# A change to a kernel

A Trainium2 kernel in Tile. Each change is traced through the code before it is run; then its result is given, and at the end why.

## The inputs

From the reference program:

~~~python
D_MODEL = 2048
BATCH = 1
SEQ = 256
DEPTH = 1
MEM_LEN = 256
XA_HEADS = 4
XA_HEAD_DIM = D_MODEL // XA_HEADS
MIX_WIDTH = D_MODEL
POOL_WIDTH = MIX_WIDTH // 2
POOL_WINDOWS = (2, 4, 8, 16)
POOL_GROUP = POOL_WIDTH // len(POOL_WINDOWS)
DN_HEAD_DIM = 128
DN_WIDTH = MIX_WIDTH - POOL_WIDTH
DN_HEADS = DN_WIDTH // DN_HEAD_DIM
DN_CONV = 4
DN_CHUNK = 64
IN_WIDTH = POOL_WIDTH + 4 * DN_WIDTH + 2 * DN_HEADS
D_FF = 256 * ((8 * D_MODEL // 3 + 255) // 256)
FFN_CONV = 3
EPS = 1e-6
kernel_name = "hybrid_pool_deltanet_memxattn_convglu"
_drawn_inputs = setup_inputs
def setup_inputs(seed: int = 0) -> dict:
    key = jax.random.key(seed)
    ks = jax.random.split(key, 32)
    f32 = jnp.float32
    def nrm(i, shape, scale):
        return jax.random.normal(ks[i], shape, f32) * scale
    def gain(i, shape):
        return 1.0 + 0.02 * jax.random.normal(ks[i], shape, f32)
    dt = jnp.exp(jax.random.uniform(ks[7], (DEPTH, DN_HEADS), f32) * (math.log(0.1) - math.log(0.001)) + math.log(0.001))
    return {
        "x": nrm(0, (BATCH, SEQ, D_MODEL), 1.0),
        "mem": nrm(1, (BATCH, MEM_LEN, D_MODEL), 1.0),
        "mix_norm_g": gain(2, (DEPTH, D_MODEL)),
        "w_in": nrm(3, (DEPTH, D_MODEL, IN_WIDTH), D_MODEL ** -0.5),
        "w_pool": nrm(4, (DEPTH, len(POOL_WINDOWS), POOL_GROUP, POOL_GROUP), POOL_GROUP ** -0.5),
        "pool_scale": gain(5, (DEPTH, POOL_WIDTH)),
        "dn_conv_w": nrm(6, (DEPTH, DN_CONV, 3 * DN_WIDTH), DN_CONV ** -0.5),
        "dn_a_log": jnp.log(jax.random.uniform(ks[8], (DEPTH, DN_HEADS), f32, 1.0, 16.0)),
        "dn_dt_bias": dt + jnp.log(-jnp.expm1(-dt)),
        "dn_norm_g": gain(9, (DEPTH, DN_HEAD_DIM)),
        "w_mix_out": nrm(10, (DEPTH, MIX_WIDTH, D_MODEL), MIX_WIDTH ** -0.5),
        "xa_norm_g": gain(11, (DEPTH, D_MODEL)),
        "mem_norm_g": gain(12, (D_MODEL,)),
        "w_xq": nrm(13, (DEPTH, D_MODEL, D_MODEL), D_MODEL ** -0.5),
        "w_xkv": nrm(14, (DEPTH, D_MODEL, 2 * D_MODEL), D_MODEL ** -0.5),
        "w_xo": nrm(15, (DEPTH, D_MODEL, D_MODEL), D_MODEL ** -0.5),
        "ffn_norm_g": gain(16, (DEPTH, D_MODEL)),
        "w_gate": nrm(17, (DEPTH, D_MODEL, D_FF), D_MODEL ** -0.5),
        "w_up": nrm(18, (DEPTH, D_MODEL, D_FF), D_MODEL ** -0.5),
        "ffn_conv_w": nrm(19, (DEPTH, FFN_CONV, D_FF), FFN_CONV ** -0.5),
        "ffn_conv_b": nrm(20, (DEPTH, D_FF), 0.01),
        "w_down": nrm(21, (DEPTH, D_FF, D_MODEL), D_FF ** -0.5),
        "final_norm_g": gain(22, (D_MODEL,)),
    }
def setup_inputs(seed=0):
    import zlib
    import numpy as np
    out = dict(_drawn_inputs(seed))
    spreads = {}
    factors = {'mix_norm_g': 3.383,
     'pool_scale': 5.008,
     'dn_norm_g': 6.902,
     'xa_norm_g': 8.0,
     'mem_norm_g': 8.0,
     'ffn_norm_g': 14.463,
     'ffn_conv_b': 39.477,
     'final_norm_g': 7.99}
    for name, (base, spread) in spreads.items():
        noise = np.random.default_rng([zlib.crc32(name.encode()), seed]).standard_normal(out[name].shape)
        drawn = base * np.exp(spread * noise) if base else spread * noise
        out[name] = __import__('jax').numpy.asarray(drawn.astype(out[name].dtype))
    for name, factor in factors.items():
        out[name] = (out[name] * factor).astype(out[name].dtype)
    return out
~~~

## The kernel

This version passes the check below. Parts that the changes do not touch are left out, as marked.

~~~python
from contextlib import ExitStack
import numpy as np
import concourse.bacc as bacc
import concourse.bass as bass
import concourse.tile as tile
from concourse import mybir
from concourse.bass_utils import run_bass_kernel_spmd
F32 = mybir.dt.float32
F32R = mybir.dt.float32r
AF = mybir.ActivationFunctionType
ALU = mybir.AluOpType
AX = mybir.AxisListType
NOSYNC = mybir.DependencyInfo(mybir.DependencyClass.NoSync, mybir.DependencyReason.DATA)
P = 128
D = 2048
T = 256
M = 256
KT = D // P
HEADS = 8
NFF = 44
EPS = 1e-6
PRM = {}
# ... lines 23 to 27 left out
NPRM = _n
CST = {}
# ... lines 30 to 33 left out
NCST = _n
def hybrid_trunk(ctx, tc, a, out):
    nc = tc.nc
    act, dve, pool, pe = nc.scalar, nc.vector, nc.gpsimd, nc.tensor
    per = ctx.enter_context(tc.tile_pool(name="per", bufs=1))
    pre = ExitStack()
    psg = pre.enter_context(tc.tile_pool(name="psg", bufs=3, space=bass.MemoryType.PSUM))
    psd = pre.enter_context(tc.tile_pool(name="psd", bufs=4, space=bass.MemoryType.PSUM))
    pss = pre.enter_context(tc.tile_pool(name="pss", bufs=1, space=bass.MemoryType.PSUM))
    st = pre.enter_context(tc.tile_pool(name="st", bufs=1, side="right"))
    small = [pss, "s", 1]
    def big(name, shape, dt):
        return per.tile(shape, dt, name=name, tag="big", bufs=3)
    def ev(name, n=T):
        return per.tile([P, n], F32, name=name, tag="ev", bufs=4)
    lanes = {}
    def job(lane, gen):
        lanes.setdefault(lane, []).append(gen)
    def advance(lane):
        while lanes.get(lane):
            try:
                next(lanes[lane][0])
                return
            except StopIteration:
                lanes[lane].pop(0)
    def pump(anchor):
        for lane in list(lanes):
            if lanes[lane]:
                with tc.issue_after(anchor.ins):
                    advance(lane)
    def drain(lane):
        while lanes.get(lane):
            advance(lane)
    prm = per.tile([P, NPRM], F32, name="prm")
    cst = per.tile([P, NCST], F32, name="cst")
    def pv(k, i=None, j=None):
        s, e = PRM[k]
        if i is None:
            return prm[:, s:e]
        return prm[:, s + i:s + (i + 1 if j is None else j)]
    def cv(k):
        s, e = CST[k]
        return cst[:, s:e]
    def split(hi, lo, src):
        act.copy(hi, src)
        return dve.tensor_tensor(lo, src, hi.bitcast(F32), ALU.subtract)
    def split_scaled(hi, lo, src, g):
        act.activation(hi, src, AF.Copy, scale=g)
        dve.scalar_tensor_tensor(lo, src, g, hi.bitcast(F32), ALU.mult, ALU.subtract)
    def load_raw(src, shape, name):
        r = st.tile(shape, F32, name=name, tag="raw", bufs=3)
        nc.sync.dma_start(r, src)
        return r
    last_split = [None]
    def wsplit(raw, n, name):
        shape = [P, n, raw.shape[2]]
        out_ = []
        for g in range(0, raw.shape[1], n):
            m = min(n, raw.shape[1] - g)
            hi = st.tile(shape, F32R, name=name + "h", tag="whi", bufs=4)
            lo = st.tile(shape, F32R, name=name + "l", tag="wlo", bufs=4)
            last_split[0] = split(hi[:, :m], lo[:, :m], raw[:, g:g + m])
            out_.append((hi, lo))
        return out_
    def unit(src, name, raw=None):
        if raw is None:
            raw = load_raw(src, [P, src.shape[1], P], name)
        gr = wsplit(raw, 8, name)
        return lambda k: (gr[k // 8][0][:, k % 8, :], gr[k // 8][1][:, k % 8, :])
    def gemm_part(ps, u, src, k0, n, tot):
        i = None
        for k in range(n):
# ... lines 106 to 117 left out
    def gemm(units, src, nks, name):
        ps = psg.tile([P, 512], F32, name=name, tag="g")
        k0 = 0
        for u, nk in zip(units, nks):
            gemm_part(ps, u, src, k0, nk, sum(nks))
            k0 += nk
        return ps
    def evac(ps, name):
        c = ev(name + "c")
        act.copy(c, ps[:, T:])
        o = ev(name + "m")
        dve.tensor_tensor(o, ps[:, :T], c, ALU.add)
        return o
    def colsum(ps, sqs):
        for t in range(2):
            for n, sq in enumerate(sqs):
                pe.matmul(ps[:, t:t + 1], sq[:, t * P:(t + 1) * P], cv("ones")[:, :1],
                          start=n == 0, stop=n == len(sqs) - 1)
    def rfinish(sums, r, rb, name):
        ms = per.tile([P, 2], F32, name=name + "ms")
        dve.tensor_scalar(ms, sums, 1.0 / D, EPS, ALU.mult, ALU.add)
        pool.tensor_tensor(r, ms, cv("half")[:, :2], ALU.pow)
# ... lines 140 to 143 left out
            dve.tensor_scalar(dg[:, t * P:(t + 1) * P], cv("ident"), r[:, t:t + 1], None, ALU.mult)
        yield
        pb = small[0].tile([P, 512], F32, name=name + "pb", tag=small[1], bufs=small[2])
        pe.matmul(pb[:, :T], cv("ones"), dg, start=True, stop=True)
        act.copy(rb, pb[:, :T])
    def rtiles(name, bcast=True):
        r = per.tile([P, 2], F32, name=name + "r")
        return r, per.tile([P, T], F32, name=name + "rb", tag="rb", bufs=2) if bcast else None
    def rnorm(sqs, name, bcast=True):
        r, rb = rtiles(name, bcast)
        def run():
            yield
            ps = small[0].tile([P, 512], F32, name=name + "ps", tag=small[1], bufs=small[2])
            colsum(ps, sqs)
            yield from rfinish(ps[:, :2], r, rb, name)
        return r, rb, run()
    with tc.tile_pool(name="dn", bufs=1, reuse_waits="tile") as dn:
        nc.sync.dma_start(prm, a["prm"])
        hT = big("hT", [P, KT, 2, T], F32R)
        xraw = [st.tile([P, 8, T], F32, name="xraw", tag="raw", bufs=3) for _ in range(2)]
        w0 = st.tile([P, KT, P], F32, name="w0", tag="raw", bufs=3)
        ba = dn.tile([P, KT, 16], F32, name="ba", tag="sq", bufs=1)
        def ld(dst, src, lo, hi):
            nc.sync.dma_start(dst[:, lo:hi], src[:, lo:hi])
        ld(xraw[0], a["xT"][0], 0, 2)
# ... lines 169 to 176 left out
        bah = dn.tile([P, KT, 16], F32R, name="bah", tag="C", bufs=2)
        bal = dn.tile([P, KT, 16], F32R, name="bal", tag="C", bufs=2)
        hsrc = lambda k: hT[:, k]
        bps = psg.tile([P, 512], F32, name="bps", tag="g")
        ps0 = psg.tile([P, 512], F32, name="in_k", tag="g")
        u0 = [None, None]
        def first(ps, kt, h, l):
            full = hT[:, kt].rearrange("p s t -> p (s t)")
            if kt == KT - 1:
                pe.matmul(ps[:, T:], l, hT[:, kt, 0, :], start=False, stop=False)
                pe.matmul(ps, h, full, start=False, stop=True)
            else:
                pe.matmul(ps, h, full, start=kt == 0, stop=False)
                pe.matmul(ps[:, T:], l, hT[:, kt, 0, :], start=False, stop=False)
        for c in range(4):
# ... lines 192 to 196 left out
            if c % 2 == 1:
                g = c // 2
                hi = st.tile([P, 8, P], F32R, name="w0h", tag="whi", bufs=4)
                lo = st.tile([P, 8, P], F32R, name="w0l", tag="wlo", bufs=4)
# ... lines 201 to 210 left out
        sm = lambda name: dn.tile([P, HEADS, 2], F32, name=name)
        beta, sbA, rsA, sbeA, negA = (sm(n) for n in ("beta", "sbA", "rsA", "sbeA", "negA"))
        fl = lambda t: t.rearrange("p h t -> p (h t)")
        eg = dn.tile([P, 2, HEADS, 2], F32, name="eg")
        egc, egs = eg[:, 0], eg[:, 1]
        Dm = [dn.tile([P, 4, P], F32, name=f"Dm{p}") for p in range(4)]
        last_exp = [None]
        def decays():
            bc = dn.tile([16, T], F32, name="bc", tag="xp", bufs=3)
# ... lines 220 to 222 left out
            lps = pss.tile([P, 512], F32, name="lps", tag="s")
            for t in range(2):
                pe.transpose(lps[:, t * 16:(t + 1) * 16], bc[:, t * P:(t + 1) * P], cv("ident")[0:16, 0:16])
            lg = dn.tile([P, 2, 16], F32, name="lg")
# ... lines 227 to 238 left out
            ea = dn.tile([P, 8], F32, name="ea")
# ... lines 240 to 258 left out
            mgr = dn.tile([P, P], F32R, name="mgr", tag="ktok", bufs=1)
# ... lines 260 to 262 left out
            gps = pss.tile([P, 512], F32, name="gps", tag="s")
# ... lines 264 to 267 left out
            for q in range(4):
                gm = dn.tile([P, 4, P], F32, name="gm", tag="sq", bufs=1)
                for i in range(4):
                    dve.tensor_scalar(gm[:, i, :], cv("mle"), ggf[:, q * 4 + i:q * 4 + i + 1], None, ALU.mult)
                gh, gl = (dn.tile([P, 4, P], F32R, name=n, tag="C", bufs=2) for n in ("gh", "gl"))
# ... lines 273 to 275 left out
                dps = psd.tile([P, 512], F32, name="dps", tag="d")
# ... lines 277 to 282 left out
        Yall = dn.tile([P, 16, P], F32, name="Yall")
        Y = [Yall[:, 4 * p:4 * p + 4] for p in range(4)]
        pool.memset(Yall, 0.0)
        kall = dn.tile([P, HEADS, T], F32, name="kall")
        pt = lambda name: psd.tile([P, 4, P], F32, name=name, tag="d")
        st4 = lambda name, tag=None, bufs=1: dn.tile([P, 4, P], F32, name=name, tag=tag or name, bufs=bufs)
        sm4 = lambda name: dn.tile([P, 4], F32, name=name, tag=name, bufs=2)
        junk = lambda: dn.tile([P, P], F32, name="junk", tag="vse", bufs=1)
        def conv_feature(ps, comp, h, dst, name):
            m = evac(ps, name)
            xp = dn.tile([P, T + 3], F32, name=name + "xp", tag="xp", bufs=3)
            pool.memset(xp[:, 0:3], 0.0)
            pool.tensor_tensor(xp[:, 3:], m, rxb, ALU.mult)
            base = (comp * HEADS + h) * 4
            act.activation(dst, xp[:, 0:T], AF.Copy, scale=pv("dn_conv", base))
            for k in range(1, 4):
                dve.scalar_tensor_tensor(dst, xp[:, k:k + T], pv("dn_conv", base + k), dst, ALU.mult, ALU.add)
        U = []
        def key_pair(p):
            if p % 2 == 0:
                U.append(dn.tile([P, 8, P], F32, name="U", tag="u4", bufs=2))
# ... lines 304 to 327 left out
            pool.tensor_tensor(fl(rsA)[:, c], kn, cv("half")[:, 8:12], ALU.pow)
            dve.tensor_tensor(fl(sbeA)[:, c], sb, fl(egs)[:, c], ALU.mult)
            yield
        scr = ctx.enter_context(tc.tile_pool(name="scr", bufs=1, space=bass.MemoryType.DRAM))
        inv_done = [False] * 4
        def inverses():
            us = scr.tile([P, 16, P], F32, name="us")
            for g in range(2):
                nc.sync.dma_start(us[:, g * 8:(g + 1) * 8, :], U[g])
            W = dn.tile([P, 16, 16], F32, name="W", tag="vse", bufs=1)
# ... lines 338 to 340 left out
            V = dn.tile([P, 16, 16], F32, name="V", tag="ktok", bufs=1)
            pool.memset(V, 0.0)
            pool.memset(V.rearrange("p r c -> p (r c)")[:, ::17], 1.0)
            for j in range(15):
                n, w = j + 1, 15 - j
                tmp = dn.tile([P, n, w], F32, name="tmp", tag="Zc", bufs=1)
# ... lines 347 to 349 left out
            vs_ = scr.tile([P, 16, 16], F32, name="vscr")
# ... lines 351 to 356 left out
            for p in range(4):
                u4 = U[p // 2][:, (p % 2) * 4:(p % 2) * 4 + 4]
                for l in range(2):
                    C = st4("C", "C", 2)
                    pool.tensor_tensor(C, u4, lvl[:, l].unsqueeze(1).to_broadcast([P, 4, P]), ALU.mult)
                    Z = st4("Z", "sq")
# ... lines 363 to 381 left out
                Zc = dn.tile([P, 4, 64], F32, name="Zc", tag="Zc", bufs=1)
                act.copy(Zc[0:64], zp[0:64, :, 0:64])
                yield
                qp = psd.tile([P, 4, 64], F32, name="qp6", tag="d")
# ... lines 386 to 389 left out
                pp_ = psd.tile([P, 4, 64], F32, name="pp6", tag="d")
# ... lines 391 to 394 left out
        def delta_pair(p, q2, v2, z2):
# ... lines 396 to 399 left out
            def more(n):
                if p == 3:
                    for _ in range(n):
                        yield
# ... lines 404 to 415 left out
            pool.tensor_tensor(sq_, qn, cv("half")[:, :4], ALU.pow)
# ... lines 417 to 425 left out
            R = st4("R")
            for j in range(4):
                act.activation(R[:, j], vps[:, j], AF.Copy, scale=rs[:, j:j + 1])
            kps = psd.tile([P, 512], F32, name="kps", tag="d")
            for i in range(2):
                pe.transpose(kps[:, i * P:(i + 1) * P], kp[:, i, 0:P], cv("ident"))
            kt_ = dn.tile([P, 2, P], F32, name="ktok", tag="ktok", bufs=1)
# ... lines 433 to 438 left out
            wps = psd.tile([P, 2, P], F32, name="wps", tag="d")
# ... lines 440 to 442 left out
            vse = dn.tile([P, 2, P], F32, name="vse", tag="vse", bufs=1)
# ... lines 444 to 449 left out
            sps = psd.tile([P, 2, P], F32, name="sps", tag="d")
            for i in range(2):
                pe.matmul(sps[:, i], kt_[:, i], vse[:, i], start=True, stop=True)
            S = dn.tile([P, 2, P], F32, name="S", tag="vse", bufs=1)
# ... lines 454 to 456 left out
            cps = psd.tile([P, 2, 2, P], F32, name="cps", tag="d")
# ... lines 458 to 460 left out
            qse = dn.tile([P, 2, P], F32, name="qse", tag="ktok", bufs=1)
# ... lines 462 to 468 left out
            w1 = psd.tile([P, 2, P], F32, name="w1", tag="d")
# ... lines 470 to 490 left out
            pool.tensor_tensor(f2, f1, cv("half")[:, :4], ALU.pow)
# ... lines 492 to 505 left out
        def pool_out(n, mx, wp):
            for _ in range(6 + n):
                yield
            for o_ in range(2):
                wu = lambda k: (wp[:, 0, k, o_ * P:(o_ + 1) * P], wp[:, 1, k, o_ * P:(o_ + 1) * P])
                ps = psd.tile([P, 512], F32, name="pool", tag="d")
# ... lines 512 to 518 left out
        def pool_group(n):
            wpr = load_raw(a["w_pool"][n], [P, 2, 256], "wp")
            wp = dn.tile([P, 2, 2, 256], F32R, name="wp", tag="u4", bufs=2)
            split(wp[:, 0], wp[:, 1], wpr)
            mx = [dn.tile([P, 2, T], F32R, name="mx", tag="C", bufs=2) for _ in range(2)]
            for c in range(2):
# ... lines 525 to 527 left out
                A = dn.tile([P, T + 16], F32, name="pA", tag="xp", bufs=3)
# ... lines 529 to 531 left out
                for l in range(n + 1):
                    s = 1 << l
                    lo = 2 * s - 1
                    B = dn.tile([P, T + 16], F32, name="pB", tag="xp", bufs=3)
# ... lines 536 to 540 left out
                m16 = dn.tile([P, 16], F32, name="m16", tag="m16", bufs=1)
# ... lines 542 to 547 left out
        def memory():
            mT = big("mT", [P, KT, 2, T], F32R)
            mbox.append(mT)
            msum = dn.tile([P, 2], F32, name="msum")
            for c in range(2):
# ... lines 553 to 565 left out
                ps = pss.tile([P, 512], F32, name="mps", tag="s")
# ... lines 567 to 583 left out
        for p in range(4):
            q2, v2, z2 = (dn.tile([P, 2, T], F32, name=n, tag=n, bufs=b) for n, b in (("q2", 2), ("v2", 1), ("z2", 2)))
# ... lines 586 to 590 left out
            for i in range(2):
                ps = gemm([unit(a["w_in"][32 + 2 * p + i], "wi")], hsrc, [KT], "in_z")
                m = evac(ps, "z")
                pool.tensor_tensor(z2[:, i, :], m, rxb, ALU.mult)
            if yT is None:
                yT = big("yT", [P, KT, 2, T], F32R)
            job("dp", delta_pair(p, q2, v2, z2))
            if p == 1:
                job("mem", memory())
        for n in range(4):
            pool_group(n)
        mT = mbox[0]
        KV = big("KV", [P, 2, 16, T], F32)
        Kt = KV[:, 0]
        Vt = KV[:, 1].rearrange("p a b -> p (a b)").rearrange("p (m d) -> p m d", m=2)
        for f in range(16):
            ps = gemm([unit(a["w_k"][f], "wk")], lambda k: mT[:, k], [KT], "kk")
            if f == 0:
                drain("mem")
            m = evac(ps, "k")
            pool.tensor_tensor(Kt[:, f, :], m, rmb, ALU.mult)
        for n in range(4):
            pvs = [psd.tile([P, 512], F32, name="pvs", tag="d") for _ in range(2)]
            for kg in range(4):
                raw = load_raw(a["w_v"][n, kg], [P, 4, 512], "wv")
                gr = wsplit(raw, 2, "wv")
                for k in range(4):
                    kt = kg * 4 + k
# ... lines 619 to 626 left out
            for m_ in range(2):
                act.activation(Vt[:, m_, n * 512:(n + 1) * 512], pvs[m_], AF.Copy, scale=rm[:, m_:m_ + 1])
        drain("dn")
        drain("dp")
        drain("pool")
    xp_ = ctx.enter_context(tc.tile_pool(name="xres", bufs=1, reuse_waits="tile"))
    xres = xp_.tile([P, KT, T], F32, name="xres")
    for c in range(2):
        nc.sync.dma_start(xres[:, c * 8:(c + 1) * 8, :], a["xT"][c])
    def residual(ps, f):
        first = dve.tensor_tensor(xres[:, f, :], ps[:, :T], xres[:, f, :], ALU.add)
        dve.tensor_tensor(xres[:, f, :], ps[:, T:], xres[:, f, :], ALU.add)
        return first
    def squared(f, sqa, name):
        if f == 0:
            act.activation(sqa, xres[:, f, :], AF.Square)
            return
        s = ev(name + "s")
        act.activation(s, xres[:, f, :], AF.Square)
        pool.tensor_tensor(sqa, sqa, s, ALU.add)
    def ssum(name, n=1):
        return [xp_.tile([P, T], F32, name=f"{name}{i}", tag=f"ssum{i}", bufs=1) for i in range(n)]
    sq2 = ssum("sq2")
    h2T = big("h2T", [P, KT, 2, T], F32R)
    for f in range(16):
        ps = gemm([unit(a["w_mix"][f], "wm")], lambda k: yT[:, k], [KT], "mix")
        residual(ps, f)
        squared(f, sq2[0], "mix")
        split_scaled(h2T[:, f, 0, :], h2T[:, f, 1, :], xres[:, f, :], pv("xa_g", f))
    r2, _, r2run = rnorm(sq2, "r2", False)
    job("r", r2run)
    JS, JP = (0,), (1, 2, 3)
    hps = []
    def scaled_rows(h, f, n):
        for i in range(n):
            act.activation(h[:, i, :], xres[:, f + i, :], AF.Copy, scale=pv("ffn_g", f + i))
        split(hps[0][:, 0, f:f + n], hps[0][:, 1, f:f + n], h)
    def stationary(f):
        if f == 0:
            hps.append(big("hP", [P, 2, KT, T], F32R))
            hps.append(big("hS", [P, 2, len(JS), 4, 2 * P], F32R))
        if f == 14:
            scaled_rows(hq.tile([P, 3, T], F32, name="hc", tag="hc", bufs=2), 12, 3)
# ... lines 670 to 672 left out
        h = hq.tile([P, 4, T], F32, name="hc", tag="hc", bufs=2)
        scaled_rows(h, f - 3, 4)
        if j not in JS:
            return
        a11, a12, a21, a22 = (h[:, k:k + 2, t * P:(t + 1) * P] for t in range(2) for k in (0, 2))
        ss = hq.tile([P, 4, 2, P], F32, name="ss", tag="ss", bufs=1)
        s5, s6, s7, s3 = (ss[:, w] for w in range(4))
        pool.tensor_tensor(s5, a21, a22, ALU.subtract)
        dve.tensor_tensor(s7, a11, a21, ALU.subtract)
        pool.tensor_tensor(s6, a11, s5, ALU.subtract)
        dve.tensor_tensor(s3, a12, s6, ALU.subtract)
        fl4 = ss.rearrange("p w k t -> p w (k t)")
        split(hps[1][:, 0, JS.index(j)], hps[1][:, 1, JS.index(j)], fl4)
    oT = big("oT", [P, KT, 2, T], F32R)
    with tc.tile_pool(name="xa", bufs=1, reuse_waits="tile") as xa:
        sc = xa.tile([P, 2], F32, name="sc")
        nsc = xa.tile([P, 2], F32, name="nsc")
        def attend(h, qh, ql):
            kf = Kt[:, h * 4:h * 4 + 4, :]
            kh, kl = (xa.tile([P, 4, M], F32R, name=n, tag=n, bufs=1) for n in ("kh", "kl"))
            split(kh, kl, kf)
            yield
            sps = psd.tile([P, 2, M], F32, name="scps", tag="d")
# ... lines 696 to 701 left out
            mxs = xa.tile([P, 2], F32, name="mxs", tag="mxs", bufs=2)
            dve.tensor_reduce(mxs, sps, AX.X, ALU.max)
            nb = xa.tile([P, 2], F32, name="nb", tag="nb", bufs=2)
            dve.tensor_tensor(nb, mxs, nsc, ALU.mult)
            e = xa.tile([P, 2, M], F32, name="e", tag="e", bufs=1)
            sums = xa.tile([P, 2], F32, name="sums", tag="sums", bufs=2)
            for t in range(2):
                act.activation(e[:, t], sps[:, t], AF.Exp, bias=nb[:, t:t + 1], scale=sc[:, t:t + 1],
                               accum_out=sums[:, t:t + 1])
            rsum = xa.tile([P, 2], F32, name="rsum", tag="rsum", bufs=2)
            dve.reciprocal(rsum, sums)
            for t in range(2):
                dve.tensor_scalar(e[:, t], e[:, t], rsum[:, t:t + 1], None, ALU.mult)
            vh, vl = (xa.tile([P, 2, 512], F32R, name=n, tag=n, bufs=1) for n in ("vh", "vl"))
            split(vh, vl, Vt[:, :, h * 512:(h + 1) * 512])
            yield
            yield
            tps = psd.tile([P, 2, T], F32, name="tps", tag="d")
# ... lines 720 to 722 left out
            ph, pl = (xa.tile([P, 2, T], F32R, name=n, tag=n, bufs=1) for n in ("ph", "pl"))
            split(ph, pl, tps)
            yield
            for d2 in range(2):
                ops = psd.tile([P, 2, T], F32, name="ops2", tag="d")
# ... lines 728 to 736 left out
        for h in range(4):
            qh, ql = (xa.tile([P, 4, T], F32R, name=n, tag=n, bufs=2) for n in ("qh", "ql"))
# ... lines 739 to 747 left out
        sq3 = ssum("sq3")
        osrc = lambda k: oT[:, k]
        head = []
        for f in range(3):
            u = unit(a["w_xo"][f], "wo")
            ps = psg.tile([P, 512], F32, name="xo", tag="g")
# ... lines 754 to 756 left out
        for f in range(3):
            u, ps = head[f]
            gemm_part(ps, lambda k: u(k + 12), osrc, 12, 4, KT)
            residual(ps, f)
            squared(f, sq3[0], "xo")
    hq = pre.enter_context(tc.tile_pool(name="hq", bufs=1, reuse_waits="tile"))
    for f in range(3):
        stationary(f)
    for f in range(3, 16):
        ps = gemm([unit(a["w_xo"][f], "wo")], osrc, [KT], "xo")
        added = residual(ps, f)
        if f < 15:
            squared(f, sq3[0], "xo")
            stationary(f)
    NB = NFF // 4
    hP, hS = hps
    pre.close()
    pm = ctx.enter_context(tc.tile_pool(name="pm", bufs=1, space=bass.MemoryType.PSUM, reuse_waits="tile"))
    small[:] = [pm, "t", 2]
    fp = ctx.enter_context(tc.tile_pool(name="ff", bufs=1, reuse_waits="tile"))
    ring = big("ring", [P, 8, 1024], F32)
    xspill = scr.tile([2, P, D], F32, name="xspill")
    aspill = scr.tile([NB, P, 4, T], F32, name="aspill")
    bank = lambda name: pm.tile([P, 512], F32, name=name, tag="m", bufs=6)
    turn = lambda name: pm.tile([P, 2, T], F32, name=name, tag="t", bufs=2)
    half = lambda t: slice(t * P, (t + 1) * P)
    def plain(t, k):
        return lambda j, i: (hP[:, 0, 4 * j + k + i, half(t)], hP[:, 1, 4 * j + k + i, half(t)])
    def mixed(w):
        return lambda j, i: (hS[:, 0, JS.index(j), w, half(i)], hS[:, 1, JS.index(j), w, half(i)])
    A11, A12, A21, A22 = (plain(t, k) for t in range(2) for k in (0, 2))
    S5, S6, S7, S3 = (mixed(w) for w in range(4))
    def product(ps, stat, j, w, first=False, last=False):
        for i in range(2):
            xh, xl = stat(j, i)
            wh, wl = w[0][:, i], w[1][:, i]
            pe.matmul(ps, xh, wh, start=first and i == 0, stop=False, skip_group_check=True)
            pe.matmul(ps, xh, wl, start=False, stop=False, skip_group_check=True)
            m = pe.matmul(ps, xl, wh, start=False, stop=last and i == 1, skip_group_check=True)
        pump(m)
    head_b = NB - 3
    acts = {}
    def rows_of_x():
        for q in range(8):
            t, n = q % 2, q // 2
            yield
            tp = pm.tile([P, 512], F32, name="xtp", tag="t", bufs=2)
            for i in range(4):
                pe.transpose(tp[:, half(i)], xres[:, 4 * n + i, half(t)], cv("ident"))
            xt = fp.tile([P, 512], F32, name="xt", tag="sg", bufs=2)
            act.copy(xt, tp)
            nc.sync.dma_start(xspill[t, :, n * 512:(n + 1) * 512], xt)
            yield
    def convolve(b, cg, cu):
        if b == head_b:
            ac = acts[b] = fp.tile([P, 4, 2, T], F32R, name="ac", tag="ac", bufs=1)
        else:
            af = acts[b] = fp.tile([P, 4, T], F32, name="af", tag="af", bufs=2)
        for p in range(2):
            yield
            gt, ut = turn("gt"), turn("ut")
            for ps, src in ((gt, cg), (ut, cu)):
                for i in range(2):
                    for t in range(2):
                        pe.transpose(ps[:, i, half(t)], src[t][:, half(2 * p + i)], cv("ident"))
            yield
            sg = fp.tile([P, 2, T], F32, name="sg", tag="sg", bufs=2)
            for i in range(2):
                f = 4 * b + 2 * p + i
                act.activation(sg[:, i], gt[:, i], AF.Identity, bias=pv("ffn_cb", f), scale=pv("ffn_cw", 3 * f + 2))
                for s in (1, 2):
                    dve.scalar_tensor_tensor(sg[:, i, s:], gt[:, i, :T - s], pv("ffn_cw", 3 * f + 2 - s), sg[:, i, s:],
                                             ALU.mult, ALU.add)
                yield
            act.activation(sg, sg, AF.Silu)
            yield
            s = slice(2 * p, 2 * p + 2)
            if b == head_b:
                dve.tensor_tensor(sg, ut, sg, ALU.mult)
                yield
                split(ac[:, s, 0], ac[:, s, 1], sg)
            else:
                dve.tensor_tensor(af[:, s], ut, sg, ALU.mult)
            yield
        if b < head_b:
            nc.sync.dma_start(aspill[b], af)
    raw = lambda b, j, w: fp.tile([P, 2, 512], F32, name="wr", tag="wr", bufs=6)
    def load(b, j, w):
        r = raw(b, j, w)
        nc.sync.dma_start(r, a["w_gu"][b, j, :, w])
        return r
    def last_row():
        squared(15, sq3[0], "xo")
        scaled_rows(fp.tile([P, 1, T], F32, name="h15", tag="sg", bufs=2), 15, 1)
        r3, _, run = rnorm(sq3, "r3", False)
        job("r", run)
        return r3
    def parts(src):
        h = fp.tile([P, 2, 512], F32R, name="wh", tag="wh", bufs=5)
        l = fp.tile([P, 2, 512], F32R, name="wl", tag="wl", bufs=5)
        cast[:] = [act.copy(h, src)]
        less[:] = [dve.tensor_tensor(l, src, h.bitcast(F32), ALU.subtract)]
        return h, l
    cast, less = [], []
    slot = [0]
    def sumtile():
        slot[0] += 1
        return ring[:, slot[0] % 8].rearrange("p (i c) -> p i c", i=2)
    def results():
        return [fp.tile([P, 512], F32, name=n, tag=n, bufs=1) for n in ("c11", "c12", "c21", "c22", "q1", "u2")]
    job("xr", rows_of_x())
    c11, c12, c21, c22, q1, u2 = results()
    for b in range(NB):
        b1, b3, b5, b6, b7 = (bank(n) for n in ("b1", "b3", "b5", "b6", "b7"))
        t2s, b21s = {}, {}
        for j in JS:
            f_, l_ = j == JS[0], j == JS[-1]
            b11, b22, b12 = load(b, j, 0), load(b, j, 2), load(b, j, 1)
            w11, w22 = parts(b11), parts(b22)
            if (b, j) == (0, 0):
                tc.add_manual_dep(added.ins, less[-1].ins.name, NOSYNC, reason="the last row's sums behind the first parts")
                with tc.issue_after(cast[-1].ins):
                    r3 = last_row()
            product(b1, A11, j, w11, first=f_)
            product(b3, S3, j, w22, first=f_)
            t1, t2, t3 = sumtile(), sumtile(), sumtile()
            dve.tensor_tensor(t1, b11, b12, ALU.add)
            product(b5, S5, j, parts(t1), first=f_, last=l_)
            dve.tensor_tensor(t2, t1, b22, ALU.add)
            product(b6, S6, j, parts(t2), first=f_, last=l_)
            dve.tensor_tensor(t3, b12, b22, ALU.add)
            product(b7, S7, j, parts(t3), first=f_)
            t2s[j] = t2
            b21s[j] = load(b, j, 3)
        if b == 0:
            drain("r")
        if b:
            c11, c12, c21, c22, q1, u2 = results()
        act.copy(q1, b1)
        dve.tensor_tensor(u2, b6, q1, ALU.subtract)
        dve.tensor_tensor(q1, b5, u2, ALU.add)
        dve.tensor_tensor(c22, q1, b7, ALU.subtract)
        b2 = bank("b2")
        for j in JP:
            f_, l_ = j == JP[0], j == JP[-1]
            w = parts(load(b, j, 1))
            product(b3, A11, j, w)
            product(b2, A21, j, w, first=f_)
            w = parts(load(b, j, 2))
            product(b3, A12, j, w, last=l_)
            product(b2, A22, j, w, last=l_)
            w = parts(load(b, j, 0))
            product(b1, A11, j, w)
            product(b7, A21, j, w)
            w = parts(load(b, j, 3))
            product(b1, A12, j, w)
            product(b7, A22, j, w)
        act.activation(c22, c22, AF.Copy, scale=r3[:, 1:2])
        act.activation(q1, q1, AF.Copy, scale=r3[:, 0:1])
        act.activation(u2, u2, AF.Copy, scale=r3[:, 1:2])
        dve.scalar_tensor_tensor(c12, b3, r3[:, 0:1], q1, ALU.mult, ALU.add)
        dve.scalar_tensor_tensor(c22, b2, r3[:, 1:2], c22, ALU.mult, ALU.add)
        for j in JS:
            l_ = j == JS[-1]
            product(b1, A12, j, parts(b21s[j]), last=l_)
            dve.tensor_tensor(t2s[j], t2s[j], b21s[j], ALU.add)
            product(b7, A22, j, parts(t2s[j]), last=l_)
        act.activation(c11, b1, AF.Copy, scale=r3[:, 0:1])
        dve.scalar_tensor_tensor(c21, b7, r3[:, 1:2], u2, ALU.mult, ALU.subtract)
        job("cv", convolve(b, (c11, c21), (c12, c22)))
    drain("xr")
    arow = big("arow", [P, head_b, 4, T], F32)
    for b in range(head_b):
        nc.sync.dma_start(arow[:, b], aspill[b])
        acts[b] = arow[:, b]
    aring = big("aring", [P, 4, 4, 2, T], F32R)
    fin = big("fin", [P, 3, D], F32)
    for t in range(2):
        nc.sync.dma_start(fin[:, t], xspill[t])
    nc.sync.dma_start(fin[:, 2], a["fin_row"])
    acc = {}
    def accs(n):
        for t in range(2):
            acc[t, n] = bank("acc") if n < 3 else pm.tile([P, 512], F32, name="acc", tag="t", bufs=2)
    accs(0)
    accs(1)
    blocks = [head_b, head_b + 1, *range(head_b), NB - 1]
    order = [b * 4 + i for b in blocks for i in range(4)]
    def both(n):
        b = blocks[n]
        s = aring[:, n % 4]
        split(s[:, :, 0], s[:, :, 1], acts[b])
        acts[b] = s
    def down(k, t, n, w, first, last):
        ah, al = (acts[k // 4][:, k % 4, s, half(t)] for s in range(2))
        wh, wl = (x[:, n % 2] for x in w)
        pe.matmul(acc[t, n], ah, wh, start=first, stop=False)
        pe.matmul(acc[t, n], ah, wl, start=False, stop=False)
        return pe.matmul(acc[t, n], al, wh, start=False, stop=last)
    def rows(k, c):
        rw = fp.tile([P, 2, 512], F32, name="wd", tag="wr", bufs=6)
        nc.sync.dma_start(rw, a["w_down"][k, :, c])
        return parts(rw)
    both(1)
    steps = [(k, c) for c in range(2) for k in order[:4]] + [(k, c) for k in order[4:-2] for c in range(2)]
    for m, (k, c) in enumerate(steps):
        if m == 4:
            drain("cv")
            accs(2)
            accs(3)
        n = blocks.index(k // 4)
        if k % 4 == 2 and c == 0 and 0 < n < NB - 1:
            both(n + 1)
        w = rows(k, c)
        for t in range(2):
            for n in (2 * c, 2 * c + 1):
                i = down(k, t, n, w, k == order[0], False)
            pump(i)
    late = [(k, [rows(k, c) for c in range(2)]) for k in order[-2:]]
    fs = xp_.tile([P, 64], F32, name="fs")
    ssq, msf, rf = fs[:, 0:8].rearrange("p (t n) -> p t n", t=2), fs[:, 8:10], fs[:, 10:12]
    def scaled(t, c, eng):
        if eng is act:
            act.activation(fin[:, t, c], fin[:, t, c], AF.Copy, scale=rf[:, t:t + 1])
        else:
            dve.tensor_scalar(fin[:, t, c], fin[:, t, c], rf[:, t:t + 1], None, ALU.mult)
    col = lambda n, m=1: slice(n * 512, (n + m) * 512)
    for t in range(2):
        for n in range(4):
            for k, w in late:
                down(k, t, n, w[n // 2], False, k == order[-1])
            c = col(n)
            i = dve.tensor_tensor(fin[:, t, c], acc[t, n], fin[:, t, c], ALU.add)
            junk = fp.tile([P, 512], F32, name="fj", tag="sg", bufs=2)
            s = act.activation(junk, fin[:, t, c], AF.Square, accum_out=ssq[:, t, n:n + 1])
            if t == 1 and n in (1, 2):
                with tc.issue_after(s.ins):
                    scaled(0, col(2 * n - 2), act)
                with tc.issue_after(i.ins):
                    scaled(0, col(2 * n - 1), dve)
                nc.sync.dma_start(out[0, :, col(2 * n - 2, 2)], fin[:, 0, col(2 * n - 2, 2)])
            if (t, n) != (1, 3):
                with tc.issue_after(i.ins):
                    dve.tensor_tensor(fin[:, t, c], fin[:, t, c], fin[:, 2, c], ALU.mult)
        dve.tensor_reduce(msf[:, t:t + 1], ssq[:, t], AX.X, ALU.add)
        dve.tensor_scalar(msf[:, t:t + 1], msf[:, t:t + 1], 1.0 / D, EPS, ALU.mult, ALU.add)
        pool.tensor_tensor(rf[:, t:t + 1], msf[:, t:t + 1], cv("half")[:, :1], ALU.pow)
    scaled(1, col(2), dve)
    dve.scalar_tensor_tensor(fin[:, 1, col(3)], fin[:, 1, col(3)], rf[:, 1:2], fin[:, 2, col(3)], ALU.mult, ALU.mult)
    scaled(1, col(0, 2), act)
    nc.sync.dma_start(out[1, :, col(2, 2)], fin[:, 1, col(2, 2)])
    nc.scalar.dma_start(out[1, :, col(0, 2)], fin[:, 1, col(0, 2)])
def _constants():
    i = np.arange(P)
    r, c = i[:, None], i[None, :]
    blocks = np.zeros((P, NCST), np.float32)
    def put(k, v):
        s, e = CST[k]
        blocks[:, s:e] = v
    put("ident", r == c)
    put("ones", 1.0)
    put("mle", r <= c)
    put("mgt", r > c)
    lv = []
    for s in (16, 32):
        lv.append((r // (2 * s) == c // (2 * s)) & (r // s % 2 == 0) & (c // s % 2 == 1))
    put("lvl", np.concatenate(lv, 1))
    inv = np.concatenate([1.0 / np.minimum(np.arange(1, 17), w) for w in (2, 4, 8, 16)])
    put("inv", inv[None, :])
    put("half", np.array([-0.5] * 8 + [0.5] * 8)[None, :])
    return blocks
def _layout(inp):
    g = {k: np.asarray(v) for k, v in inp.items()}
    c = np.ascontiguousarray
    feat = lambda w: c(w.reshape(KT, P, -1, P).transpose(2, 1, 0, 3))
    w_in = g["w_in"][0]
    xkv = g["w_xkv"][0]
# ... lines 1034 to 1062 left out
def kernel(**inputs):
    nc = bacc.Bacc("TRN2", target_bir_lowering=False, num_devices=1, dynamic_dma_scratch_size=1024)
    arrays = _layout(inputs)
    a = {k: nc.dram_tensor(f"in_{k}", v.shape, mybir.dt.from_np(v.dtype), kind="ExternalInput").ap()
         for k, v in arrays.items()}
    out = nc.dram_tensor("out_0_dram", (2, P, D), F32, kind="ExternalOutput").ap()
    with tile.TileContext(nc) as tc:
        with ExitStack() as ctx:
            hybrid_trunk(ctx, tc, a, out)
    r = run_bass_kernel_spmd(nc, [{f"in_{k}": v for k, v in arrays.items()}], core_ids=[0])
    o = r.results[0]["out_0_dram"]
    return np.ascontiguousarray(o.reshape(1, T, D))
~~~

## The check

Each version is built for the chip and then run in the instruction-level simulator with its race detector on. The run must end, and the outputs must be finite and agree with the reference within bounds. A version can fail by a data race, a semaphore race, a deadlock, NaN or inf, wrong values, a read of memory that it has not written, or a refusal by the build. The simulator fills memory that was never written with NaN and refuses most reads of bytes that still belong to an earlier tile. Tile gives a tile its slot at its first write; tiles of one tag take their slots in the order in which the code first writes them, while other ready work may be reordered; a deadlock over slots is found when the kernel is built.

## Change 1, to the kernel above

~~~diff
--- before.py
+++ after.py
@@ -655,7 +655,7 @@
         split_scaled(h2T[:, f, 0, :], h2T[:, f, 1, :], xres[:, f, :], pv("xa_g", f))
     r2, _, r2run = rnorm(sq2, "r2", False)
     job("r", r2run)
-    JS, JP = (0,), (1, 2, 3)
+    JS, JP = (0, 1), (2, 3)
     hps = []
     def scaled_rows(h, f, n):
         for i in range(n):
@@ -807,133 +807,160 @@
             act.copy(xt, tp)
             nc.sync.dma_start(xspill[t, :, n * 512:(n + 1) * 512], xt)
             yield
+    latest = {}
+    def seq(i):
+        e = i.ins.engine
+        if e in latest:
+            tc.add_manual_dep(i.ins, latest[e], NOSYNC, reason="in the order of the text")
+        latest[e] = i.ins.name
+        return i
     def convolve(b, cg, cu):
         if b == head_b:
             ac = acts[b] = fp.tile([P, 4, 2, T], F32R, name="ac", tag="ac", bufs=1)
         else:
             af = acts[b] = fp.tile([P, 4, T], F32, name="af", tag="af", bufs=2)
         for p in range(2):
-            yield
             gt, ut = turn("gt"), turn("ut")
             for ps, src in ((gt, cg), (ut, cu)):
                 for i in range(2):
                     for t in range(2):
-                        pe.transpose(ps[:, i, half(t)], src[t][:, half(2 * p + i)], cv("ident"))
+                        seq(pe.transpose(ps[:, i, half(t)], src[t][:, half(2 * p + i)], cv("ident")))
             yield
             sg = fp.tile([P, 2, T], F32, name="sg", tag="sg", bufs=2)
-            for i in range(2):
-                f = 4 * b + 2 * p + i
-                act.activation(sg[:, i], gt[:, i], AF.Identity, bias=pv("ffn_cb", f), scale=pv("ffn_cw", 3 * f + 2))
+            f = 4 * b + 2 * p
+            for i in range(2):
+                seq(act.activation(sg[:, i], gt[:, i], AF.Identity, bias=pv("ffn_cb", f + i),
+                                   scale=pv("ffn_cw", 3 * (f + i) + 2)))
+            yield
+            for i in range(2):
                 for s in (1, 2):
-                    dve.scalar_tensor_tensor(sg[:, i, s:], gt[:, i, :T - s], pv("ffn_cw", 3 * f + 2 - s), sg[:, i, s:],
-                                             ALU.mult, ALU.add)
-                yield
-            act.activation(sg, sg, AF.Silu)
+                    seq(dve.scalar_tensor_tensor(sg[:, i, s:], gt[:, i, :T - s], pv("ffn_cw", 3 * (f + i) + 2 - s),
+                                                 sg[:, i, s:], ALU.mult, ALU.add))
+                yield
+            seq(act.activation(sg, sg, AF.Silu))
             yield
             s = slice(2 * p, 2 * p + 2)
             if b == head_b:
-                dve.tensor_tensor(sg, ut, sg, ALU.mult)
-                yield
-                split(ac[:, s, 0], ac[:, s, 1], sg)
+                seq(dve.tensor_tensor(sg, ut, sg, ALU.mult))
+                yield
+                seq(act.copy(ac[:, s, 0], sg))
+                seq(dve.tensor_tensor(ac[:, s, 1], sg, ac[:, s, 0].bitcast(F32), ALU.subtract))
             else:
-                dve.tensor_tensor(af[:, s], ut, sg, ALU.mult)
-            yield
-        if b < head_b:
-            nc.sync.dma_start(aspill[b], af)
-    raw = lambda b, j, w: fp.tile([P, 2, 512], F32, name="wr", tag="wr", bufs=6)
-    def load(b, j, w):
-        r = raw(b, j, w)
-        nc.sync.dma_start(r, a["w_gu"][b, j, :, w])
-        return r
+                seq(dve.tensor_tensor(af[:, s], ut, sg, ALU.mult))
+                yield
+                if p == 1 and b < head_b:
+                    nc.sync.dma_start(aspill[b], af)
+            yield
     def last_row():
         squared(15, sq3[0], "xo")
         scaled_rows(fp.tile([P, 1, T], F32, name="h15", tag="sg", bufs=2), 15, 1)
         r3, _, run = rnorm(sq3, "r3", False)
         job("r", run)
         return r3
-    def parts(src):
+    def parts(src, put=lambda i: i):
         h = fp.tile([P, 2, 512], F32R, name="wh", tag="wh", bufs=5)
         l = fp.tile([P, 2, 512], F32R, name="wl", tag="wl", bufs=5)
-        cast[:] = [act.copy(h, src)]
-        less[:] = [dve.tensor_tensor(l, src, h.bitcast(F32), ALU.subtract)]
+        cast[:] = [put(act.copy(h, src))]
+        less[:] = [put(dve.tensor_tensor(l, src, h.bitcast(F32), ALU.subtract))]
         return h, l
     cast, less = [], []
-    slot = [0]
-    def sumtile():
-        slot[0] += 1
-        return ring[:, slot[0] % 8].rearrange("p (i c) -> p i c", i=2)
-    def results():
-        return [fp.tile([P, 512], F32, name=n, tag=n, bufs=1) for n in ("c11", "c12", "c21", "c22", "q1", "u2")]
+    raws, held, split_of, bk = {}, {}, {}, {}
+    ctile = lambda b, n: ring[:, 4 + 2 * (b % 2) + n // 2, (n % 2) * 512:(n % 2 + 1) * 512]
+    c11, c12, c21, c22 = (lambda b, n=n: ctile(b, n) for n in range(4))
+    KINDS = ("11", "22", "p1", "s3", "s1", "p2", "s2", "21", "p0", "p3", "s4")
+    USES = {"11": (("b1", A11),), "22": (("b3", S3),), "s3": (("b7", S7),), "s1": (("b5", S5),), "s2": (("b6", S6),),
+            "21": (("b1", A12),), "s4": (("b7", A22),), "p1": (("b3", A11), ("b2", A21)),
+            "p2": (("b3", A12), ("b2", A22)), "p0": (("b1", A11), ("b7", A21)), "p3": (("b1", A12), ("b7", A22))}
+    LAST = {"s1": "b5", "s2": "b6", "p2": ("b3", "b2"), "p3": "b1", "s4": "b7"}
+    plan = [(b, kind, j) for b in range(NB) for kind in KINDS for j in (JP if kind[0] == "p" else JS)]
+    NS = len(plan) // NB
+    def load(b, kind, j):
+        w = {"11": 0, "22": 2, "21": 3, "s3": 1}.get(kind, int(kind[1]) if kind[0] == "p" else None)
+        if w is None:
+            return
+        if kind == "11":
+            r = ring[:, 2 * (b % 2) + j].rearrange("p (i c) -> p i c", i=2)
+        else:
+            r = fp.tile([P, 2, 512], F32, name="wr", tag="wr", bufs=8)
+        raws[b, kind, j] = r
+        nc.sync.dma_start(r, a["w_gu"][b, j, :, w])
+    def prepare(b, kind, j):
+        t = raws[b, "11", j] if kind in ("s1", "s2", "s4") else raws[b, kind, j]
+        split_of[b, kind, j] = parts(t, seq)
+        if kind in ("11", "s2"):
+            nc.gpsimd.dma_start(t, a["w_gu"][b, j, :, 1 if kind == "11" else 3], accum_op=ALU.add)
+        if kind == "p1":
+            r = raws[b, "s3", j - 2]
+            seq(dve.tensor_tensor(r, r, raws[b, "22", j - 2], ALU.add))
+        if kind == "p2":
+            r = raws[b, "11", j - 2]
+            seq(dve.tensor_tensor(r, r, raws[b, "22", j - 2], ALU.add))
+    def multiply(b, kind, j):
+        w = split_of.pop((b, kind, j))
+        for n, (name, stat) in enumerate(USES[kind]):
+            begins = (b, name) not in bk
+            if begins:
+                bk[b, name] = bank(name)
+            ends = name in LAST.get(kind, ()) and j in (JS[-1], JP[-1])
+            product(bk[b, name], stat, j, w, begins, ends)
+    def combine(b, k):
+        o = lambda name: bk[b, name]
+        if k == 3:
+            held["q1"], held["u2"] = (fp.tile([P, 512], F32, name=n, tag=n, bufs=1) for n in ("q1", "u2"))
+            seq(act.copy(held["q1"], o("b1")))
+        q1, u2 = held.get("q1"), held.get("u2")
+        if k == 14:
+            seq(dve.tensor_tensor(u2, o("b6"), q1, ALU.subtract))
+            seq(dve.tensor_tensor(q1, o("b5"), u2, ALU.add))
+            seq(dve.tensor_tensor(c22(b), q1, o("b7"), ALU.subtract))
+        if k == 16:
+            for t, s in ((c22(b), 1), (q1, 0), (u2, 1)):
+                seq(act.activation(t, t, AF.Copy, scale=r3[:, s:s + 1]))
+        if k == 18:
+            seq(dve.scalar_tensor_tensor(c12(b), o("b3"), r3[:, 0:1], q1, ALU.mult, ALU.add))
+            seq(dve.scalar_tensor_tensor(c22(b), o("b2"), r3[:, 1:2], c22(b), ALU.mult, ALU.add))
+        if k == 21:
+            seq(act.activation(c11(b), o("b1"), AF.Copy, scale=r3[:, 0:1]))
+    def finish_block(b):
+        seq(dve.scalar_tensor_tensor(c21(b), bk[b, "b7"], r3[:, 1:2], held["u2"], ALU.mult, ALU.subtract))
+        return convolve(b, (c11(b), c21(b)), (c12(b), c22(b)))
+    AHEAD, LOADS = 4, 8
+    STAGES = (4, 6, 7, 8, 10, 12, 13, 15, 17, 18, 19, 21, 24, 25)
     job("xr", rows_of_x())
-    c11, c12, c21, c22, q1, u2 = results()
-    for b in range(NB):
-        b1, b3, b5, b6, b7 = (bank(n) for n in ("b1", "b3", "b5", "b6", "b7"))
-        t2s, b21s = {}, {}
-        for j in JS:
-            f_, l_ = j == JS[0], j == JS[-1]
-            b11, b22, b12 = load(b, j, 0), load(b, j, 2), load(b, j, 1)
-            w11, w22 = parts(b11), parts(b22)
-            if (b, j) == (0, 0):
-                tc.add_manual_dep(added.ins, less[-1].ins.name, NOSYNC, reason="the last row's sums behind the first parts")
-                with tc.issue_after(cast[-1].ins):
-                    r3 = last_row()
-            product(b1, A11, j, w11, first=f_)
-            product(b3, S3, j, w22, first=f_)
-            t1, t2, t3 = sumtile(), sumtile(), sumtile()
-            dve.tensor_tensor(t1, b11, b12, ALU.add)
-            product(b5, S5, j, parts(t1), first=f_, last=l_)
-            dve.tensor_tensor(t2, t1, b22, ALU.add)
-            product(b6, S6, j, parts(t2), first=f_, last=l_)
-            dve.tensor_tensor(t3, b12, b22, ALU.add)
-            product(b7, S7, j, parts(t3), first=f_)
-            t2s[j] = t2
-            b21s[j] = load(b, j, 3)
-        if b == 0:
+    convs = {}
+    for s in range(LOADS):
+        load(*plan[s])
+    for s in range(-AHEAD, len(plan)):
+        if s + LOADS + AHEAD < len(plan) and s + AHEAD >= 0:
+            load(*plan[s + LOADS + AHEAD])
+        if s == -AHEAD:
+            for q in range(LOADS, LOADS + AHEAD):
+                load(*plan[q])
+        if s + AHEAD < len(plan):
+            prepare(*plan[s + AHEAD])
+        if s == 1 - AHEAD:
+            tc.add_manual_dep(added.ins, less[-1].ins.name, NOSYNC, reason="the last row's sums behind the first parts")
+            with tc.issue_after(cast[-1].ins):
+                r3 = last_row()
+        if s < 0:
+            continue
+        b, k = s // NS, s % NS
+        if s == 16:
             drain("r")
-        if b:
-            c11, c12, c21, c22, q1, u2 = results()
-        act.copy(q1, b1)
-        dve.tensor_tensor(u2, b6, q1, ALU.subtract)
-        dve.tensor_tensor(q1, b5, u2, ALU.add)
-        dve.tensor_tensor(c22, q1, b7, ALU.subtract)
-        b2 = bank("b2")
-        for j in JP:
-            f_, l_ = j == JP[0], j == JP[-1]
-            w = parts(load(b, j, 1))
-            product(b3, A11, j, w)
-            product(b2, A21, j, w, first=f_)
-            w = parts(load(b, j, 2))
-            product(b3, A12, j, w, last=l_)
-            product(b2, A22, j, w, last=l_)
-            w = parts(load(b, j, 0))
-            product(b1, A11, j, w)
-            product(b7, A21, j, w)
-            w = parts(load(b, j, 3))
-            product(b1, A12, j, w)
-            product(b7, A22, j, w)
-        act.activation(c22, c22, AF.Copy, scale=r3[:, 1:2])
-        act.activation(q1, q1, AF.Copy, scale=r3[:, 0:1])
-        act.activation(u2, u2, AF.Copy, scale=r3[:, 1:2])
-        dve.scalar_tensor_tensor(c12, b3, r3[:, 0:1], q1, ALU.mult, ALU.add)
-        dve.scalar_tensor_tensor(c22, b2, r3[:, 1:2], c22, ALU.mult, ALU.add)
-        for j in JS:
-            l_ = j == JS[-1]
-            product(b1, A12, j, parts(b21s[j]), last=l_)
-            dve.tensor_tensor(t2s[j], t2s[j], b21s[j], ALU.add)
-            product(b7, A22, j, parts(t2s[j]), last=l_)
-        act.activation(c11, b1, AF.Copy, scale=r3[:, 0:1])
-        dve.scalar_tensor_tensor(c21, b7, r3[:, 1:2], u2, ALU.mult, ALU.subtract)
-        job("cv", convolve(b, (c11, c21), (c12, c22)))
+        if k == 1 and b:
+            convs[b - 1] = finish_block(b - 1)
+        for c in (b - 1, b - 2):
+            if c in convs and k + NS * (b - 1 - c) in STAGES:
+                next(convs[c])
+        combine(b, k)
+        multiply(*plan[s])
+    job("cv", finish_block(NB - 1))
     drain("xr")
     arow = big("arow", [P, head_b, 4, T], F32)
     for b in range(head_b):
         nc.sync.dma_start(arow[:, b], aspill[b])
         acts[b] = arow[:, b]
     aring = big("aring", [P, 4, 4, 2, T], F32R)
-    fin = big("fin", [P, 3, D], F32)
-    for t in range(2):
-        nc.sync.dma_start(fin[:, t], xspill[t])
-    nc.sync.dma_start(fin[:, 2], a["fin_row"])
     acc = {}
     def accs(n):
         for t in range(2):
@@ -954,7 +981,7 @@
         pe.matmul(acc[t, n], ah, wl, start=False, stop=False)
         return pe.matmul(acc[t, n], al, wh, start=False, stop=last)
     def rows(k, c):
-        rw = fp.tile([P, 2, 512], F32, name="wd", tag="wr", bufs=6)
+        rw = fp.tile([P, 2, 512], F32, name="wd", tag="wr", bufs=8)
         nc.sync.dma_start(rw, a["w_down"][k, :, c])
         return parts(rw)
     both(1)
@@ -967,6 +994,11 @@
         n = blocks.index(k // 4)
         if k % 4 == 2 and c == 0 and 0 < n < NB - 1:
             both(n + 1)
+            if n == NB - 2:
+                fin = big("fin", [P, 3, D], F32)
+                for t in range(2):
+                    nc.sync.dma_start(fin[:, t], xspill[t])
+                nc.sync.dma_start(fin[:, 2], a["fin_row"])
         w = rows(k, c)
         for t in range(2):
             for n in (2 * c, 2 * c + 1):
~~~

### Trace

1. The diff, in its order.
 - `JS, JP` become `(0, 1), (2, 3)`, so `hS` has two j entries.
 - `seq` adds NoSync edges per engine.
 - `convolve` loses its leading `yield`, gains one after the `Identity` activations, and moves the `aspill` store before its last `yield`.
 - `load`, `parts`, `sumtile` and `results` become `load`, `prepare`, `multiply`, `combine` and `finish_block`. Sums are made in place, two of them by gpsimd DMAs with `accum_op=ALU.add`. The c tiles move into `ring[:, 4..7]`, and tag `wr` goes to 8 buffers.
 - The block loop becomes a flat loop over `plan`. Convolutions are stepped by `STAGES`.
 - `fin` is made later, and `wd` uses 8 buffers.

2. Size of `hS`. Per partition it is 2*2*4*256*4 = 16384 bytes. Tag `big` is already sized by `[P, KT, 2, T]`, 32768 bytes, so nothing grows. In `fp`, four c tiles of 2 KiB leave and two `wr` buffers of 4 KiB arrive, a net of 0.

3. The plan. Seven S kinds times two j values give 14, and four p kinds times two give 8, so `NS` = 22. Positions: "11" 0-1, "22" 2-3, p1 4-5, s3 6-7, s1 8-9, p2 10-11, s2 12-13, "21" 14-15, p0 16-17, p3 18-19, s4 20-21. With `NB` = 11 the loop ends at s = 241, which is b = 10, k = 21.

4. Are raws loaded before use? At s = -4 `load(*plan[8])` runs, then the loop q = 8..11 runs. plan[8] and plan[9] are s1, for which `w is None` returns. plan[10] and plan[11] are p2 and are loaded a second time at s = -2 and s = -1. The second tile holds the same data and `raws` names it. The first eight `wr` tiles fill the tag, but the unread p2 tiles have no reader and return to the free pool once their DMAs finish. Later, p1 at position 4 touches `raws[b, "s3", 0]` from position 6, already loaded because loads run eight ahead of `prepare`.

5. Sums. `prepare` of "11" splits b11, then the DMA adds w = 1, giving t1. p1 turns the s3 raw into b12 + b22. s1 splits t1, p2 adds b22, s2 splits t2, and the DMA adds w = 3 for s4. These match the old t1, t2, t3 and the last sum. The Trainium skill's page on DMA allows accumulation only from GpSimd (SWDGE), and `nc.gpsimd.dma_start` is that. It also warns that an accumulate beside another access of the same bytes must be waited for; every access goes through tracked views of `ring`, so Tile orders them.

6. PSUM banks. First uses per block are b1, b3, b2, b7, b5, b6: six banks of tag "m", with two of tag "t", eight in all. q1 is copied at k = 3, after b1 has only its two "11" products. b7 is read at k = 14 after s3 (6-7) and before p0 (16). b3 and b2 are read at k = 18 after p2 (11). b1 is read at k = 21 after p3 (19). `finish_block` reads b7 at k = 1 of the next block, before that block's b7 begins at k = 6. `name in "b5"` is a substring test on equal-length names, so it gives equality.

7. Split buffers. At step s the live splits are s to s+4, five sets for `bufs=5`. The set of s-1 was consumed before `prepare(s+4)` in the text, so no circular wait follows.

8. Yields in `convolve`. For b other than `head_b`, each p yields after the transposes (1), after Identity (2), after each i of the vector ops (3, 4), after Silu (5), after the product into `af[:, s]` (6), and at the common end (7). Two p values make 14. Call 8 issues the p = 1 transposes, call 12 its Silu, call 13 `af[:, 2:4]`, call 14 the store.

9. Stages. `STAGES` has 14 entries: 4, 6, 7, 8, 10, 12, 13 for p = 0; 15, 17, 18, 19, 21, 24, 25 for p = 1. Entries 24 and 25 are reached only through `c = b - 2`, with k + 22 at k = 2 and 3 of the block after next. First trip: convolution 0 starts at b = 1, k = 1, takes 12 calls in b = 1 and two in b = 2. Middle trip: convolution 4 takes 12 calls in b = 5 and two in b = 6. Convolution 8 (`head_b` = 8) takes 12 calls in b = 9 and its last two, with the final split into `ac`, at b = 10, k = 2 and 3. Those are complete.

10. Last trip: who finishes convolution 9? It is created at b = 10, k = 1 and gets calls at k = 4 through 21, twelve of them, ending with Silu of p = 1. Calls 13 and 14 need b = 11, but `range(-AHEAD, len(plan))` stops at b = 10. After the loop only `job("cv", finish_block(NB - 1))` is queued, which is convolution 10. `convs[9]` is in no lane, so neither `pump` nor `drain("cv")` advances it. The product `seq(dve.tensor_tensor(af[:, s], ut, sg, ALU.mult))` for s = 2:4 of block 9 is never emitted.

11. Who reads those bytes? `blocks` is `[8, 9, 0..7, 10]`, so `both(1)` runs `split(s[:, :, 0], s[:, :, 1], acts[9])` over the whole `[P, 4, T]`. `acts[9]` is the `af` tile, of which only `[:, 0:2]` was written, at call 6 (k = 12). Its slot in tag "af" (2 buffers) was last filled by a tile of an earlier block, so the other half, 2*256*4 = 2048 bytes per partition, still belongs to that tile. The simulator refuses such a read.

12. The tag `big` afterwards. `arow` and `aring` can take the slots of `hP` and `hS`; `ring` still serves convolution 10. `fin` is now created at n = 9, after `drain("cv")` at m = 4, so `ring` can be released first. The late `fin` closes this wait, and `fin` is bound before `scaled` is called.

13. Startup order. `added` is set behind the "11", j = 1 split, which waits for `ring`, hence for oT's last matmul reads. Those matmuls do not need `added`, so no cycle appears. r3 is drained at s = 16 before `combine(0, 16)` uses it. The passages of `stationary` that are left out do not bear on step 10.

14. Weighing. Builder space, PSUM banks, order edges and the accumulating DMAs show no earlier fault. The missing two calls of convolution 9 are certain on every schedule, and the first effect is the read in `both(1)` of the never-written half of `acts[9]`. The forecast is a refused read of bytes not written for that tile.

Verdict before the run: it reads memory that it has not written, or goes out of bounds (chance of passing: 4 in 100).

### Result

The version read memory that it had not written, or went out of bounds.

~~~text
RuntimeError: Attempt to read data for sbuf tensor af_11444 (id: 1847) accessed memory that's potentially conflicting with
  - af_10346 (line 821, 
~~~

## Trying a fix

Steps 10 and 11 found this: `af_11444` fits block 9's `af`, read whole by `both(1)`; `af_10346`, placed at line 821, is the earlier tile still owning bytes. The message is cut there. Repair: resume `convs[NB - 2]` to its end before `both(1)`; lane `cv` drains too late.

~~~diff
--- before.py
+++ after.py
@@ -955,4 +955,6 @@
         combine(b, k)
         multiply(*plan[s])
+    for _ in convs[NB - 2]:
+        pass
     job("cv", finish_block(NB - 1))
     drain("xr")
~~~

The two outstanding calls emit the product into `af[:, 2:4]` ahead of `both(1)`, so all of `acts[9]` is written; block 9 needs no store. They allocate nothing, and the product releases block 9's last `ut` and `sg` before convolution 10 asks for turns. The remaining risk is a fault in the tail that the refused read hid, such as the late `fin` or the order of convolution 10. Nothing printed points to one, so a pass is likely. Chance of passing: 85 in 100.

The patched version passed the check.

The run confirms that the two missing calls were the fault and that nothing behind them fails the check; the patched version was not run on a chip. The patch cures the fault, since block 9's last product is now issued, and it adds no manual edge beyond those that come with that product's own `seq` call. It gives up only the stepping of those two calls between products. Convolution 10 is still pumped through lane "cv".

## Why change 1 failed

The rule comes from the stated check: most reads of bytes that still belong to an earlier tile are refused, and this one was.

In the passing kernel every convolution was a job in lane "cv". `pump` advanced block 9's during the 31 products of block 10, and its last write came in the 12th call.

On a chip (not run) the code would feed an earlier block's activations to half of block 9's down projection, so the output would be wrong.

The trace in hindsight. The forecast was right. Step 10 decided it by counting the calls of convolution 9 to the end of the loop, and step 11 carried the count to the bytes that are read; both hold. The patched version passes, which settles the doubts over the doubly loaded p2 tiles (step 4), the accumulating DMAs (step 5) and the start-up order (step 13), for the simulator only. The trace named no second fault, and the run showed none.

To carry over. When generators drained through a lane are instead stepped by a fixed schedule that reaches into later blocks, count the calls that each of the last generators gets before the first read of what it writes, and compare them with the number of the call that makes its last write.
